# A change to a kernel

A Trainium2 kernel in Tile. Each change is traced through the code before it is run; then its result is given, and at the end why.

## The inputs

From the reference program:

~~~python
D_MODEL = 1024
BATCH = 1
SEQ = 2048
DEPTH = 1
DEC_BATCH = 8
DEC_SEQ = 8
PAST_LEN = 16384
PAGE_SIZE = 128
MIX_WIDTH = D_MODEL
S5_WIDTH = MIX_WIDTH // 2
S5_GROUP = 16
S5_GROUPS = S5_WIDTH // S5_GROUP
S5_STATE = 64
HG_WIDTH = MIX_WIDTH - S5_WIDTH
HG_HEAD_DIM = 128
HG_HEADS = HG_WIDTH // HG_HEAD_DIM
HG_CHUNK = 64
IN_COLS = S5_WIDTH + 4 * HG_WIDTH
D_FF = ((-(-8 * D_MODEL // 3) + 255) // 256) * 256
EPS = 1e-6
DT_MIN = 1e-3
DT_MAX = 1e-1
kernel_name = "hymba_s5_hgrn2_decode_step"
_drawn_inputs = setup_inputs
def setup_inputs(seed: int = 0) -> dict:
    key = jax.random.key(seed)
    ks = jax.random.split(key, 32)
    f32 = jnp.float32
    nrm = lambda k, s, sc: jax.random.normal(k, s, f32) * sc
    n_idx = jnp.arange(S5_STATE, dtype=f32)
    a_re = -0.5 * jnp.exp(nrm(ks[5], (DEPTH, S5_GROUPS, S5_STATE), 0.02))
    a_im = jnp.pi * n_idx + nrm(ks[6], (DEPTH, S5_GROUPS, S5_STATE), 0.01)
    log_dt = jax.random.uniform(ks[7], (DEPTH, S5_GROUPS), f32, math.log(DT_MIN), math.log(DT_MAX))
    return {
        "x_prompt": nrm(ks[0], (BATCH, SEQ, D_MODEL), 1.0),
        "x_sample": nrm(ks[1], (DEC_BATCH, DEC_SEQ, D_MODEL), 1.0),
        "state_s5_re": nrm(ks[2], (DEPTH, DEC_BATCH, S5_GROUPS, S5_STATE), 0.5),
        "state_s5_im": nrm(ks[3], (DEPTH, DEC_BATCH, S5_GROUPS, S5_STATE), 0.5),
        "state_hgrn": nrm(ks[4], (DEPTH, DEC_BATCH, HG_HEADS, HG_HEAD_DIM, HG_HEAD_DIM), 0.5),
        "lb_param": nrm(ks[8], (DEPTH + 1, HG_WIDTH), 0.5),
        "norm_mix": 1.0 + nrm(ks[9], (DEPTH, D_MODEL), 0.02),
        "w_in": nrm(ks[10], (DEPTH, D_MODEL, IN_COLS), D_MODEL ** -0.5),
        "s5_a_re": a_re,
        "s5_a_im": a_im,
        "s5_log_dt": log_dt,
        "s5_b_re": nrm(ks[11], (DEPTH, S5_GROUPS, S5_STATE, S5_GROUP), (2 * S5_GROUP) ** -0.5),
        "s5_b_im": nrm(ks[12], (DEPTH, S5_GROUPS, S5_STATE, S5_GROUP), (2 * S5_GROUP) ** -0.5),
        "s5_c_re": nrm(ks[13], (DEPTH, S5_GROUPS, S5_GROUP, S5_STATE), (2 * S5_STATE) ** -0.5),
        "s5_c_im": nrm(ks[14], (DEPTH, S5_GROUPS, S5_GROUP, S5_STATE), (2 * S5_STATE) ** -0.5),
        "s5_d": nrm(ks[15], (DEPTH, S5_WIDTH), 1.0),
        "s5_w_glu": nrm(ks[16], (DEPTH, S5_WIDTH, S5_WIDTH), S5_WIDTH ** -0.5),
        "hg_norm": 1.0 + nrm(ks[17], (DEPTH, HG_HEAD_DIM), 0.02),
        "w_out": nrm(ks[18], (DEPTH, MIX_WIDTH, D_MODEL), MIX_WIDTH ** -0.5),
        "norm_ffn": 1.0 + nrm(ks[19], (DEPTH, D_MODEL), 0.02),
        "w_gate": nrm(ks[20], (DEPTH, D_MODEL, D_FF), D_MODEL ** -0.5),
        "w_up": nrm(ks[21], (DEPTH, D_MODEL, D_FF), D_MODEL ** -0.5),
        "w_down": nrm(ks[22], (DEPTH, D_FF, D_MODEL), D_FF ** -0.5),
        "norm_final": 1.0 + nrm(ks[23], (D_MODEL,), 0.02),
    }
def setup_inputs(seed=0):
    import zlib
    import numpy as np
    out = dict(_drawn_inputs(seed))
    spreads = {}
    factors = {'s5_a_re': 3.518, 'hg_norm': 6.861, 'norm_ffn': 4.185, 'norm_final': 2.907}
    for name, (base, spread) in spreads.items():
        noise = np.random.default_rng([zlib.crc32(name.encode()), seed]).standard_normal(out[name].shape)
        drawn = base * np.exp(spread * noise) if base else spread * noise
        out[name] = __import__('jax').numpy.asarray(drawn.astype(out[name].dtype))
    for name, factor in factors.items():
        out[name] = (out[name] * factor).astype(out[name].dtype)
    return out
~~~

## The kernel

This version passes the check below. Parts that the changes do not touch are left out, as marked.

~~~python
from contextlib import ExitStack
import numpy as np
import concourse.bass as bass
import concourse.tile as tile
from concourse import mybir
from concourse._compat import with_exitstack
F32 = mybir.dt.float32
F32R = mybir.dt.float32r
I32 = mybir.dt.int32
AF = mybir.ActivationFunctionType
ALU = mybir.AluOpType
AX = mybir.AxisListType
PSUM = bass.MemoryType.PSUM
DRAM = bass.MemoryType.DRAM
P = 128
D = 1024
KD = 8
TP = 2048
NS = 8
TS = 64
TOK = TP + TS
SW = 512
DFF = 2816
NF = DFF // P
EPS = 1e-6
L = 8
NCK = TOK // L
NPAIR = 16
HEADS = 4
GROUPS = [[(0, 512)], [(512, 512)], [(1024, 512)], [(1536, 256), (1792, 320)]]
NB = 4
AW = 576
LEVELS = [1, 2, 4, 8, 16]
PIECE = 1024
def pieces_of(n):
    per = PIECE // n
    return [(k, min(per, KD - k)) for k in range(0, KD, per)]
def host_constants():
# ... lines 39 to 45 left out
    seq = (np.arange(P)[:, None] // 8 % 4 == np.arange(4)[None, :]).astype(np.float32)
# ... lines 47 to 154 left out
def hgrn_constants(e):
    nc = e.nc
    v = nc.vector
    ps = e.ps_h
    with e.tc.tile_pool(name="lbp", bufs=1) as pool:
        raw = pool.tile([12, P], F32, name="lbraw")
        nc.sync.dma_start(raw[0:8, :], e.i["lb_param"].rearrange("l (h d) -> (l h) d", d=P))
        nc.sync.dma_start(raw[8:9, :], e.i["hg_norm"])
        pt = ps.tile([P, 12], F32, tag="h", name="lbt")
        nc.tensor.transpose(pt[:, 0:9], raw[0:9, :], e.ident[0:9, 0:9])
        lt = pool.tile([P, 2, 4], F32, name="lbT")
        v.tensor_copy(lt.rearrange("p a b -> p (a b)"), pt[:, 0:8])
        e.hgn = e.const.tile([P, 1], F32, name="hgn")
# ... lines 168 to 171 left out
        v.tensor_tensor(d, lt, m[:, None, :].to_broadcast([P, 2, 4]), op=ALU.subtract)
        ex = exact_exp(e, pool, d, [P, 2, 4], "lbe")
        s = pool.tile([P, 4], F32, name="lbs")
        v.tensor_tensor(s, ex[:, 0], ex[:, 1], op=ALU.add)
        v.reciprocal(s, s)
        lb = pool.tile([P, 4], F32, name="lb")
        v.tensor_tensor(lb, ex[:, 0], s, op=ALU.mult)
        e.c1 = e.const.tile([P, 4], F32, name="c1")
        e.nc1 = e.const.tile([P, 4], F32, name="nc1")
        e.c2 = e.const.tile([P, 4], F32, name="c2")
# ... lines 182 to 190 stand in the diff
    e.nc.scalar.activation(hi, raw, AF.Copy)
    eng.tensor_tensor(lo, raw, hi.bitcast(F32), op=ALU.subtract)
def k_view(ap, f):
    return ap.rearrange("p (k f) -> p k f", f=f)
def load_unit(e, src, name, eng, keep=None):
    raw = raw_tile(e, name)
    e.nc.sync.dma_start(raw, src)
    hi, lo = wtile(e, name)
    split(e, raw, hi, lo, eng)
    if keep is not None:
        e.nc.sync.dma_start(keep[:, 0], hi.bitcast(F32))
        e.nc.sync.dma_start(keep[:, 1], lo.bitcast(F32))
    return hi, lo
def load_pair(e, src, name, z=PIECE):
    hi, lo = wtile(e, name)
    e.nc.sync.dma_start(hi[:, :z].bitcast(F32), src[:, 0, :z])
    e.nc.sync.dma_start(lo[:, :z].bitcast(F32), src[:, 1, :z])
    return hi, lo
def unit_k(u):
    h, l = (k_view(x, P) for x in u)
    return [(h[:, k], l[:, k]) for k in range(KD)]
def mm3(e, out, whl, xhl, start=True, stop=True, part=None):
    n = len(whl)
    seq = [(k, a, b) for k in range(n) for a in range(2) for b in range(2) if not (a and b)]
    lo, hi = part or (0, len(seq))
    for i in range(lo, hi):
        k, a, b = seq[i]
        e.nc.tensor.matmul(out, whl[k][a], xhl[k][b], start=start and i == 0, stop=stop and i == len(seq) - 1)
def tiles_of(t0, n):
    r = []
    while n > 0:
        w = min(P, n)
        r.append((t0, w))
# ... lines 224 to 244 stand in the diff
    return pr
def row_sums(e, t0, n, name):
    nc = e.nc
# ... lines 248 to 311 stand in the diff
        keep = e.wx_s[4 * h + i]
        if b == 0:
            out.append(load_unit(e, e.i["w_in_u"][4 * c + h], f"{nme}{h}", e.nc.vector, keep))
        else:
            out.append(load_pair(e, keep, f"{nme}{h}_{b}"))
    return out
class Hb:
    pass
def proj_head(e, b, h, op, units, parts=12):
    nc = e.nc
    T0 = GROUPS[b][0][0]
    nm = f"{b}_{h}"
    s_ = Hb()
    s_.vt = e.hpool.tile([P, AW], F32, tag="vt", name=f"vt_{nm}", bufs=1)
    s_.f = e.hpool.tile([P, AW], F32, tag="f", name=f"f_{nm}", bufs=1)
    s_.k = e.hpool.tile([P, AW], F32, tag="k", name=f"k_{nm}")
    s_.q = e.hpool.tile([P, AW], F32, tag="q", name=f"q_{nm}")
    s_.g = e.hpool.tile([P, AW], F32, tag="g", name=f"g_{nm}")
    per = parts // 4
    ng = len(op)
    for i, nme in enumerate("vfqg"):
        wk = unit_k(units[i])
        steps = []
        for t0, n, xk in op:
            ps = e.ps_mm.tile([P, 512], F32, tag="mm", name=f"ps_{nme}{h}_{t0}")
            steps.append((t0, n, xk, ps))
        cuts = [(g, a) for g in range(ng) for a in range(0, 24, 8)] if ng == 1 else [(g, a) for g in range(ng) for a in (0, 12)]
        size = 8 if ng == 1 else 12
        for ci, (gidx, a) in enumerate(cuts):
            t0, n, xk, ps = steps[gidx]
            mm3(e, ps[:, :n], wk, xk, part=(a, a + size))
            if a + size == 24:
                s = slice(t0 - T0, t0 - T0 + n)
                ps = ps[:, :n]
                if nme == "f":
                    nc.scalar.activation(s_.f[:, s], ps, AF.Tanh, scale=0.5)
                    nc.vector.tensor_scalar(s_.k[:, s], s_.f[:, s], e.nc1[:, h:h + 1], e.c1[:, h:h + 1], op0=ALU.mult, op1=ALU.add)
                    nc.vector.tensor_scalar(s_.f[:, s], s_.f[:, s], e.c1[:, h:h + 1], e.c2[:, h:h + 1], op0=ALU.mult, op1=ALU.add)
# ... lines 350 to 357 left out
def hgrn_setup(e):
    nc = e.nc
    e.S = e.hc.tile([P, HEADS, P], F32, name="S")
    e.att = []
    for i in range(2):
        a = e.hc.tile([P, 4, P], F32, name=f"att{i}")
        nc.gpsimd.memset(a, 0.0)
        e.att.append(a)
    e.qm = e.hc.tile([P, 2, 160], F32, name="qm")
    nc.gpsimd.memset(e.qm, 0.0)
def hgrn(e, b, h, s_):
# ... lines 369 to 372 left out
    W = sum(n for _, n in GROUPS[b])
# ... lines 374 to 378 left out
    hs = slice(0, P)
    v = e.hpool.tile([P, 5, P], F32, tag="v", name=f"v_{nm}")
    tl = tiles_of(0, W)
# ... lines 382 to 396 left out
    def parts(sample):
# ... lines 398 to 401 left out
    for pr, cr, n in parts(samp):
# ... lines 403 to 423 left out
    ss = e.hw2.tile([P, 8], F32, tag="ss", name=f"ss_{nm}")
# ... lines 425 to 443 left out
    def sample():
        s0 = raw_tile(e, f"s0_{nm}").rearrange("p (b v) -> p b v", v=P)
# ... lines 446 to 449 left out
        po = e.ps_h.tile([P, 4, P], F32, tag="h", name=f"pos_{nm}")
# ... lines 451 to 482 left out
        for pr, cr, n in parts(sm):
# ... lines 484 to 488 left out
        for _ in sample():
# ... lines 490 to 517 left out
    sall = e.hw.tile([P, 4, P], F32, tag="sall", name=f"sall_{nm}")
# ... lines 519 to 528 left out
    po = e.ps_h.tile([P, 4, P], F32, tag="h", name=f"po_{nm}")
# ... lines 530 to 543 left out
def s5_prep(e):
    nc = e.nc
    v = nc.vector
    G = 32
    with e.tc.tile_pool(name="s5p", bufs=1) as pool, e.tc.tile_pool(name="s5pf", bufs=1) as pf:
        ps = e.ps_h
        def pst(shape, name):
            return ps.tile(shape, F32, tag="h", name=name)
        raw = pool.tile([16, 3, P], F32, name="araw")
# ... lines 553 to 556 left out
        dr = pool.tile([G, 16], F32, name="draw")
# ... lines 558 to 573 left out
        are, aim = av[:, 0], av[:, 1]
# ... lines 575 to 584 left out
        def double(tab, n):
            b = [tab[:, a, n:n + 1].to_broadcast([P, n, 16]) for a in range(2)]
            x1 = t1[:, :n * 16].rearrange("p (a b) -> p a b", b=16)
# ... lines 588 to 599 left out
        v.tensor_tensor(s1, are, are, op=ALU.mult)
# ... lines 601 to 604 left out
        v.tensor_tensor(s1, nr, are, op=ALU.mult)
# ... lines 606 to 608 left out
        v.tensor_tensor(s1, ni, are, op=ALU.mult)
# ... lines 610 to 613 left out
        x1 = t1[:, :256].rearrange("p (a b) -> p a b", b=16)
# ... lines 615 to 620 left out
        for a in range(2):
# ... lines 622 to 624 left out
            pg = pt.rearrange("p t (q g c) -> p t q g c", q=4, g=2)
# ... lines 626 to 643 left out
        for f in range(4):
# ... lines 645 to 667 left out
            x1 = t1[:, :128].rearrange("p (a b) -> p a b", b=16)
            shg = [P, 8, 16]
            v.tensor_tensor(x1, dT[:, 8 * f:8 * f + 8, None].to_broadcast(shg), e.eyec[:, None, :].to_broadcast(shg), op=ALU.mult)
            pr = pst([P, 4, 2, 16], f"ptr{f}")
# ... lines 672 to 676 left out
def s5_states_in(e, io, ps):
    nc = e.nc
    st = io.tile([P, 2, P], F32, tag="st", name="st0")
    for a, nme in enumerate(("state_s5_re", "state_s5_im")):
        nc.sync.dma_start(st[:, a], e.i[nme][0].rearrange("b (q g) n -> (b q) (g n)", g=2))
    stp = ps.tile([P, 2, P], F32, tag="x", name="pst")
    for a in range(2):
        nc.tensor.transpose(stp[:, a], st[:, a], e.ident)
    e.st2 = io.tile([P, 2, NS, NPAIR], F32, name="st2")
    nc.scalar.activation(e.st2.rearrange("p a b q -> p a (b q)"), stp, AF.Copy)
    e.fin = io.tile([P, 2, NS, NPAIR], F32, name="fin")
    e.finp = io.tile([P, 2, NPAIR], F32, name="finp")
# ... lines 689 to 695 left out
    fo = io.tile([P, 2, P], F32, tag="st", name="fo")
# ... lines 697 to 699 left out
    fo2 = io.tile([P, 2, P], F32, tag="st", name="fo2")
# ... lines 701 to 705 left out
    eng.tensor_tensor(t1, prev, ar.to_broadcast(two), op=ALU.mult)
    eng.tensor_tensor(t2, prev, ai.to_broadcast(two), op=ALU.mult)
    eng.tensor_tensor(dst, dst, t1, op=ALU.add)
# ... lines 709 to 720 left out
def s5_v(e, io, ps, f, t):
# ... lines 722 to 730 left out
    tr = io.tile([P, L, 8, 16], F32, tag="cB", name=f"tr{f}")
    nc.gpsimd.memset(tr, 0.0)
    for j in range(L):
        nc.sync.dma_start(tr[0:16 * (j + 1), j], e.ro_s[f, 16 * (7 - j):P])
    for q in range(NQ):
        pv = [ps.tile([P, NCK], F32, tag="x", name=f"pv{f}{q}{a}") for a in range(2)]
# ... lines 737 to 740 left out
        for a in range(2):
            nc.scalar.activation(H[:, a, q, NS + 1:], pv[a][:, NS:], AF.Copy)
            nc.scalar.activation(VS[:, a, q], pv[a][:, :NS], AF.Copy)
        yield
    t.T = io.tile([P, 8, L, 16], F32, tag="T", name=f"T{f}")
    nc.scalar.activation(t.T, tr.rearrange("p j g c -> p g j c"), AF.Copy)
    t.ca = io.tile([P, 2, NQ, 8, 16], F32, tag="cB", name=f"cal{f}")
    nc.sync.dma_start(t.ca, e.ca_s[f])
    Hb_ = H[:, :, :, NS + 1:].rearrange("p a q (b i) -> p a q b i", i=16)
    t1 = io.tile([P, 2, 15, 15], F32, tag="t1", name=f"t1{f}")
    t2 = io.tile([P, 2, 15, 15], F32, tag="t2", name=f"t2{f}")
    A = e.a8[:, :, :, qs]
# ... lines 753 to 760 left out
    for q in range(NQ):
        s5_update(eng, Hb_[:, :, q, 1:16, 0:15], Hb_[:, :, q, 0:15, 15:16].to_broadcast([P, 2, 15, 15]),
                  A[:, 0, None, 1:16, q][:, :, None, :], A[:, 1, None, 1:16, q][:, :, None, :], [P, 15, 15], t1, t2)
    tv = [io.tile([P, 2, NQ, NS], F32, tag=f"tv{x}", name=f"tv{x}{f}") for x in range(2)]
    s5_update(nc.gpsimd, VS, H[:, :, :, 0:NS], a1[0], a1[1], [P, NQ, NS], *tv)
    nc.gpsimd.tensor_copy(e.fin[:, :, :, qs].rearrange("p a b q -> p a q b"), VS)
    nc.gpsimd.tensor_copy(e.finp[:, :, qs], H[:, :, :, NCK])
# ... lines 768 to 775 stand in the diff
        for a in range(2):
            for g in range(2):
                r = slice(g * 64, g * 64 + 64)
# ... lines 779 to 789 stand in the diff
        for _ in s5_v(e, io, ps, f, t):
            yield
        if f < 3:
            nxt = s5_load(e, io, f + 1)
        for _ in range(gaps):
            yield
        for _ in s5_y(e, io, ps, f, t):
            yield
        if f < 3:
            t = nxt
    s5_states_out(e, io, ps)
    yield
def glu_load(e, pool):
    nc = e.nc
    wr = pool.tile([P, 4, SW], F32, name="gwr")
    wh = pool.tile([P, 4, SW], F32R, name="gwh")
    wl = pool.tile([P, 4, SW], F32R, name="gwl")
    nc.sync.dma_start(wr, e.i["s5_w_glu"][0].rearrange("(k p) f -> p k f", p=P))
    nc.scalar.activation(wh, wr, AF.Copy)
    nc.gpsimd.tensor_tensor(wl, wr, wh.bitcast(F32), op=ALU.subtract)
    return wh, wl
def glu(e, pool, ps, w):
    nc = e.nc
    wh, wl = w
    NB_ = 44
    W = NB_ * L
    for n0 in range(0, NCK, NB_):
        g = pool.tile([P, 4, L, NB_], F32, tag="gg", name=f"gg{n0}")
        for k in range(4):
            nc.sync.dma_start(g[:, k], e.g_s[k * P:(k + 1) * P, :, n0:n0 + NB_])
        hi = pool.tile([P, 4, L, NB_], F32R, tag="ghi", name=f"ghi{n0}")
        lo = pool.tile([P, 4, L, NB_], F32R, tag="glo", name=f"glo{n0}")
        nc.scalar.activation(hi, g, AF.Copy)
        nc.gpsimd.tensor_tensor(lo, g, hi.bitcast(F32), op=ALU.subtract)
        for f in range(4):
            pz = ps.tile([P, 512], F32, tag="x", name=f"pz{n0}_{f}")
            mm3(e, pz[:, :W], [(wh[:, k, f * P:(f + 1) * P], wl[:, k, f * P:(f + 1) * P]) for k in range(4)],
                [(hi[:, k].rearrange("p j n -> p (j n)"), lo[:, k].rearrange("p j n -> p (j n)")) for k in range(4)])
            th = pool.tile([P, NB_, L], F32, tag="th", name=f"th{n0}_{f}", bufs=2)
            nc.scalar.activation(th, pz[:, :W].rearrange("p (j n) -> p n j", j=L), AF.Tanh, scale=0.5)
            nc.vector.tensor_scalar(th, th, 0.5, 0.5, op0=ALU.mult, op1=ALU.add)
            nc.vector.tensor_tensor(th, th, g[:, f].rearrange("p j n -> p n j"), op=ALU.mult)
            rows = slice(f * P, (f + 1) * P)
            fl = th.rearrange("p n j -> p (n j)")
            if n0 == 0:
                nc.sync.dma_start(e.y_s[rows, TP:TOK], fl[:, :TS])
                nc.sync.dma_start(e.y_s[rows, 0:W - TS], fl[:, TS:])
            else:
                nc.sync.dma_start(e.y_s[rows, n0 * L - TS:n0 * L - TS + W], fl)
            yield
def cols(x, b, gi):
    t0, n = GROUPS[b][gi]
    o = t0 - GROUPS[b][0][0]
# ... lines 843 to 849 stand in the diff
        pcs = pieces_of(n)
        op = []
# ... lines 852 to 858 stand in the diff
    yield x1
    for d in range(KD):
        u = unit_k(load_unit(e, e.i["w_out_u"][d], f"wo{d}_{b}", nc.gpsimd))
        for gi, (t0, n, yk) in enumerate(y):
            ps = e.ps_mm.tile([P, 512], F32, tag="mm", name=f"po{d}_{t0}")
            mm3(e, ps[:, :n], u, yk)
            nc.vector.tensor_tensor(cols(x1, b, gi)[:, d], cols(x1, b, gi)[:, d], ps[:, :n], op=ALU.add)
# ... lines 866 to 872 stand in the diff
            nc.scalar.activation(acc, x[:, 0:2], AF.Square)
            continue
        sq = raw_tile(e, f"sq_{name}_{j}")[:, :2 * n].rearrange("p (k t) -> p k t", t=n)
        nc.scalar.activation(sq, x[:, j:j + 2], AF.Square)
        nc.vector.tensor_tensor(acc, acc, sq, op=ALU.add)
    tl = tiles_of(0, n)
    ss = e.ps_x.tile([P, 4], F32, tag="x", name=f"ss_{name}")
# ... lines 880 to 893 stand in the diff
            raw = raw_tile(e, f"h{t0}_{j}")[:, :nk * n].rearrange("p (k t) -> p k t", t=n)
# ... lines 895 to 912 stand in the diff
                nc.vector.scalar_tensor_tensor(raw[:, i], x[:, k + i], e.gain[:, 2 * KD + k + i:2 * KD + k + i + 1], pr[:, :n],
                                               op0=ALU.mult, op1=ALU.mult)
            nc.sync.dma_start(fm(e.o["yT"], k, 2, t0, n), raw)
def ffn(e, b, op, x1):
    nc = e.nc
# ... lines 918 to 927 stand in the diff
                xc = cols(x1, b, gi)[:, d]
                nc.vector.tensor_tensor(xc, xc, ps[:, :n], op=ALU.add)
            if d == 3:
                yield
    for f0 in range(0, NF, G):
        hs = []
        for f in range(f0, f0 + G):
            hh = e.hp.tile([P, AW], F32R, tag="hh", name=f"hh{f}_{b}")
            hl = e.hp.tile([P, AW], F32R, tag="hl", name=f"hl{f}_{b}")
            ss = []
            wg = unit_k(load_unit(e, e.i["w_gate_u"][f], f"wg{f}_{b}", nc.gpsimd))
            for t0, n, xk in op:
                pg = e.ps_mm.tile([P, 512], F32, tag="mm", name=f"pg{f}_{t0}")
                mm3(e, pg[:, :n], wg, xk)
                s = e.hp.tile([P, 512], F32, tag="s", name=f"s{f}_{t0}")
                nc.scalar.activation(s[:, :n], pg[:, :n], AF.Silu)
                ss.append(s)
            yield
            if pend is not None and f == f0:
                for _ in down(*pend):
                    yield
                yield
            wu = unit_k(load_unit(e, e.i["w_up_u"][f], f"wu{f}_{b}", nc.gpsimd))
            for (t0, n, xk), s in zip(op, ss):
                pu = e.ps_mm.tile([P, 512], F32, tag="mm", name=f"pu{f}_{t0}")
                mm3(e, pu[:, :n], wu, xk)
                nc.vector.tensor_tensor(s[:, :n], s[:, :n], pu[:, :n], op=ALU.mult)
                o = slice(t0 - T0, t0 - T0 + n)
                nc.scalar.activation(hh[:, o], s[:, :n], AF.Copy)
                nc.gpsimd.tensor_tensor(hl[:, o], s[:, :n], hh[:, o].bitcast(F32), op=ALU.subtract)
            wd = load_unit(e, e.i["w_down"][0, f * P:(f + 1) * P, :], f"wd{f}_{b}", nc.gpsimd)
# ... lines 959 to 966 stand in the diff
    i = 0
    while n is None or i < n:
        try:
            r = next(gen)
        except StopIteration:
            return r, True
        i += 1
    return r, False
@with_exitstack
def body(ctx, tc, ins, outs, scratch=None, stop=9):
    e = Env()
    e.tc, e.nc, e.i, e.o = tc, tc.nc, ins, outs
    nc = e.nc
    e.const = ctx.enter_context(tc.tile_pool(name="const", bufs=1))
    dr = ctx.enter_context(tc.tile_pool(name="dram", bufs=1, space=DRAM))
    e.u_s = dr.tile([SW, L, NCK], F32, name="u_s")
    e.g_s = dr.tile([SW, L, NCK], F32, name="g_s")
    e.y_s = dr.tile([D, TOK], F32, name="y_s")
# ... lines 985 to 1119 stand in the diff
OUTS = [("yT", (D, TOK)), ("s5_re_prompt", (1, 1, 32, 64)),
        ("s5_im_prompt", (1, 1, 32, 64)), ("hgrn_prompt", (1, 1, 4, 128, 128)), ("s5_re_sample", (1, 8, 32, 64)),
        ("s5_im_sample", (1, 8, 32, 64)), ("hgrn_sample", (1, 8, 4, 128, 128))]
def tiled(w):
    n = w.shape[1] // P
    return np.ascontiguousarray(w.reshape(KD, P, n, P).transpose(2, 1, 0, 3).reshape(n, P, KD * P))
def layouts(inputs):
    a = {n: np.ascontiguousarray(inputs[n]) for n in INS}
    rows = np.concatenate([np.asarray(inputs["x_prompt"])[0], np.asarray(inputs["x_sample"]).reshape(TS, D)])
    a["xr"] = np.ascontiguousarray(rows)
    a["xT"] = np.ascontiguousarray(rows.T)
    for n, k in (("w_in_u", "w_in"), ("w_out_u", "w_out"), ("w_gate_u", "w_gate"), ("w_up_u", "w_up")):
        a[n] = tiled(np.asarray(inputs[k])[0])
    gains = [np.asarray(g).reshape(KD, P).T for g in (inputs["norm_mix"], inputs["norm_ffn"], inputs["norm_final"])]
# ... lines 1134 to 1136 left out
def kernel(**inputs):
# ... lines 1138 to 1149 left out
    y = (np.ascontiguousarray(yT[:, :TP].T).reshape(1, TP, D), np.ascontiguousarray(yT[:, TP:].T).reshape(NS, TS // NS, D))
    return y + tuple(o[n] for n, _ in OUTS[1:])
~~~

## The check

Each version is built for the chip and then run in the instruction-level simulator with its race detector on. The run must end, and the outputs must be finite and agree with the reference within bounds. A version can fail by a data race, a semaphore race, a deadlock, NaN or inf, wrong values, a read of memory that it has not written, or a refusal by the build. The simulator fills memory that was never written with NaN and refuses most reads of bytes that still belong to an earlier tile. Tile gives a tile its slot at its first write; tiles of one tag take their slots in the order in which the code first writes them, while other ready work may be reordered; a deadlock over slots is found when the kernel is built.

## Change 1, to the kernel above

~~~diff
--- before.py
+++ after.py
@@ -182,9 +182,12 @@
         v.tensor_scalar(e.c1, lb, -0.5, 0.5, op0=ALU.mult, op1=ALU.add)
         v.tensor_scalar(e.nc1, lb, 0.5, -0.5, op0=ALU.mult, op1=ALU.add)
         v.tensor_scalar(e.c2, lb, 0.5, 0.5, op0=ALU.mult, op1=ALU.add)
-def wtile(e, name):
-    return (e.pairs.tile([P, PIECE], F32R, tag="hi", name=f"h_{name}"),
-            e.pairs.tile([P, PIECE], F32R, tag="lo", name=f"l_{name}"))
+def wtile(e, name, pool=None):
+    pool = e.units if pool is None else pool
+    return (pool.tile([P, PIECE], F32R, tag="hi", name=f"h_{name}"),
+            pool.tile([P, PIECE], F32R, tag="lo", name=f"l_{name}"))
+def optile(e, name, j):
+    return wtile(e, name, e.ops if j < 4 else e.ops9)
 def raw_tile(e, name):
     return e.raws.tile([P, PIECE], F32, tag="raw", name=f"r_{name}")
 def split(e, raw, hi, lo, eng):
@@ -224,21 +227,25 @@
         t0 += w
         n -= w
     return r
-def inv_rms(e, ss, tiles, name):
-    nc = e.nc
+def parts_of(tiles):
     nt = len(tiles)
-    st = e.small.tile([P, 2, 4], F32, tag="st", name=f"st_{name}")
     full = sum(1 for t in tiles if t[1] == P)
     parts = [(P, 0, full)] if full else []
     if full < nt:
         parts.append((tiles[-1][1], full, nt))
-    for rows, a, b in parts:
-        nc.vector.tensor_scalar(st[:rows, 0, a:b], ss[:rows, a:b], 1.0 / D, EPS, op0=ALU.mult, op1=ALU.add)
-        nc.gpsimd.tensor_tensor(st[:rows, 1, a:b], st[:rows, 0, a:b], e.mhalf[:rows, 0:b - a], op=ALU.pow)
+    return parts
+def inv_rms(e, ss, tiles, r, name):
+    nc = e.nc
+    st = e.small.tile([P, 4], F32, tag="st", name=f"st_{name}")
+    for rows, a, b in parts_of(tiles):
+        nc.vector.tensor_scalar(st[:rows, a:b], ss[:rows, a:b], 1.0 / D, EPS, op0=ALU.mult, op1=ALU.add)
+        nc.gpsimd.tensor_tensor(r[:rows, a:b], st[:rows, a:b], e.mhalf[:rows, 0:b - a], op=ALU.pow)
+def spread(e, r, tiles, name):
+    nc = e.nc
     dg = e.diag.tile([P, 4, P], F32, tag="dg", name=f"dg_{name}")
-    for rows, a, b in parts:
+    for rows, a, b in parts_of(tiles):
         nc.vector.tensor_tensor(dg[:rows, a:b], e.ident[:rows, None, :].to_broadcast([rows, b - a, P]),
-                                st[:rows, 1, a:b, None].to_broadcast([rows, b - a, P]), op=ALU.mult)
+                                r[:rows, a:b, None].to_broadcast([rows, b - a, P]), op=ALU.mult)
     pr = e.ps_x.tile([P, 512], F32, tag="x", name=f"rr_{name}")
     for j, (o, w) in enumerate(tiles):
         nc.tensor.matmul(pr[:, o:o + w], e.ones[:w], dg[:w, j, :w], start=True, stop=True)
@@ -248,64 +255,52 @@
     tl = tiles_of(0, n)
     ss = e.small.tile([P, 4], F32, tag="ss", name=f"ssr_{name}")
     for j, (o, w) in enumerate(tl):
-        x = raw_tile(e, f"xr_{name}_{j}")
+        x = e.rows.tile([P, D], F32, tag="row", name=f"xr_{name}_{j}")
         nc.sync.dma_start(x[:w], e.i["xr"][t0 + o:t0 + o + w, :])
         nc.scalar.activation(x[:w], x[:w], AF.Square, accum_out=ss[:w, j:j + 1])
-    return ss, tl
+    return ss
 def fm(ap, k, nk, t0, n):
     return ap[k * P:(k + nk) * P, t0:t0 + n].rearrange("(k p) t -> p k t", p=P)
-def piece_id(b, gi, j):
-    return 4 * b + (2 if gi else 0) + j
-def pass_u(e, b, units):
-    nc = e.nc
-    for gi, (t0, n) in enumerate(GROUPS[b]):
-        pcs = pieces_of(n)
-        op = [wtile(e, f"x{t0}_{j}") for j in range(len(pcs))]
-        subs = [(0, 256), (256, 256)] if t0 == 0 else [(0, n)]
-        for s0, m in subs:
-            ss, tl = row_sums(e, t0 + s0, m, f"u{t0 + s0}")
-            pr = inv_rms(e, ss, tl, f"u{t0 + s0}")
-            for j, (k, nk) in enumerate(pcs):
-                raw = raw_tile(e, f"x{t0}_{s0}_{j}")[:, :nk * m].rearrange("p (k t) -> p k t", t=m)
-                nc.sync.dma_start(raw, fm(e.i["xT"], k, nk, t0 + s0, m))
-                for i in range(nk):
-                    nc.vector.scalar_tensor_tensor(raw[:, i], raw[:, i], e.gain[:, k + i:k + i + 1], pr[:, :m],
-                                                   op0=ALU.mult, op1=ALU.mult)
-                hi, lo = (x[:, :nk * n].rearrange("p (k t) -> p k t", t=n)[:, :, s0:s0 + m] for x in op[j])
-                split(e, raw, hi, lo, nc.gpsimd if j % 2 else nc.vector)
-            xk = op_k(op, pcs, n, s0, m)
-            for f in range(4):
-                if len(units) == f:
-                    units.append(load_unit(e, e.i["w_in_u"][f], f"u{f}", nc.gpsimd))
-                ps = e.ps_mm.tile([P, 512], F32, tag="mm", name=f"ps_u{f}_{t0}_{s0}")
-                mm3(e, ps[:, :m], unit_k(units[f]), xk)
-                us = e.upool.tile([P, L, 512 // L], F32, tag="us", name=f"us_{t0}_{s0}_{f}")
-                nc.scalar.activation(us[:, :, :m // L], ps[:, :m].rearrange("p (n j) -> p j n", j=L), AF.Copy)
-                dst = e.u_s[f * P:(f + 1) * P]
-                a = t0 + s0
-                np_ = (min(a + m, TP) - a) // L
-                nc.sync.dma_start(dst[:, :, NS + a // L:NS + a // L + np_], us[:, :, :np_])
-                if a + m > TP:
-                    nc.sync.dma_start(dst[:, :, 0:NS], us[:, :, np_:m // L])
-        for j in range(len(pcs)):
-            d = e.hx_s[piece_id(b, gi, j)]
-            z = pcs[j][1] * n
-            nc.sync.dma_start(d[:, 0, :z], op[j][0][:, :z].bitcast(F32))
-            nc.sync.dma_start(d[:, 1, :z], op[j][1][:, :z].bitcast(F32))
-def op_k(op, pcs, n, s0=0, m=None):
-    m = n if m is None else m
+def op_k(op, pcs, n):
     out = []
     for (hi, lo), (k, nk) in zip(op, pcs):
         h, l = (x[:, :nk * n].rearrange("p (k t) -> p k t", t=n) for x in (hi, lo))
-        out += [(h[:, i, s0:s0 + m], l[:, i, s0:s0 + m]) for i in range(nk)]
+        out += [(h[:, i], l[:, i]) for i in range(nk)]
     return out
-def load_op(e, b):
-    out = []
-    for gi, (t0, n) in enumerate(GROUPS[b]):
-        pcs = pieces_of(n)
-        op = [load_pair(e, e.hx_s[piece_id(b, gi, j)], f"o{t0}_{j}", pcs[j][1] * n) for j in range(len(pcs))]
-        out.append((t0, n, op_k(op, pcs, n)))
-    return out
+def op_norm(e, t0, n, r, name):
+    nc = e.nc
+    pr = spread(e, r, tiles_of(0, n), name)
+    pcs = pieces_of(n)
+    op = []
+    for j, (k, nk) in enumerate(pcs):
+        flat = raw_tile(e, f"x{name}_{j}")[:, :nk * n]
+        raw = flat.rearrange("p (k t) -> p k t", t=n)
+        nc.sync.dma_start(raw, fm(e.i["xT"], k, nk, t0, n))
+        for i in range(nk):
+            nc.vector.scalar_tensor_tensor(raw[:, i], raw[:, i], e.gain[:, k + i:k + i + 1], pr[:, :n],
+                                           op0=ALU.mult, op1=ALU.mult)
+        hi, lo = wtile(e, f"x{name}_{j}", e.ops)
+        split(e, flat, hi[:, :nk * n], lo[:, :nk * n], nc.gpsimd if j % 2 else nc.vector)
+        op.append((hi, lo))
+    return (t0, n, op_k(op, pcs, n))
+def u_prep(e, gi, t0, n):
+    r = e.rcol[:, gi]
+    inv_rms(e, row_sums(e, t0, n, f"u{t0}"), tiles_of(0, n), r, f"u{t0}")
+    return op_norm(e, t0, n, r, f"u{t0}")
+def u_mm(e, op, units):
+    nc = e.nc
+    t0, n, xk = op
+    for f in range(4):
+        ps = e.ps_mm.tile([P, 512], F32, tag="mm", name=f"ps_u{f}_{t0}")
+        mm3(e, ps[:, :n], unit_k(units[f]), xk)
+        us = e.upool.tile([P, L, 512 // L], F32, tag="us", name=f"us_{t0}_{f}")
+        nc.scalar.activation(us[:, :, :n // L], ps[:, :n].rearrange("p (n j) -> p j n", j=L), AF.Copy)
+        dst = e.u_s[f * P:(f + 1) * P]
+        np_ = (min(t0 + n, TP) - t0) // L
+        nc.sync.dma_start(dst[:, :, NS + t0 // L:NS + t0 // L + np_], us[:, :, :np_])
+        if t0 + n > TP:
+            nc.sync.dma_start(dst[:, :, 0:NS], us[:, :, np_:n // L])
+FLAT = [(t0, n) for g in GROUPS for t0, n in g]
 def head_units(e, b, h):
     out = []
     for i, (nme, c) in enumerate((("v", 3), ("f", 2), ("q", 1), ("g", 4))):
@@ -768,8 +763,9 @@
     yield
 def s5_y(e, io, ps, f, t):
     nc = e.nc
-    yb = io.tile([P, 8, NCK], F32, tag="yb", name=f"yb{f}")
     for q in range(4):
+        if q % 2 == 0:
+            yb = io.tile([P, 4, NCK], F32, tag="yb", name=f"yb{f}{q}")
         pys = [ps.tile([P, NCK], F32, tag="x", name=f"py{f}{q}{g}") for g in range(2)]
         for g in range(2):
             nc.tensor.matmul(pys[g], t.T[:, 2 * q + g].rearrange("p j c -> p (j c)"), t.u[:, 2 * q + g], start=True, stop=False)
@@ -779,11 +775,13 @@
                 nc.tensor.matmul(pys[g], t.ca[r, a, q].rearrange("p k c -> p (k c)"), t.H[r, a, q, 0:NCK],
                                  start=False, stop=a == 1)
         for g in range(2):
-            nc.scalar.activation(yb[:, 2 * q + g], pys[g], AF.Gelu_apprx_tanh)
+            nc.scalar.activation(yb[:, 2 * (q % 2) + g], pys[g], AF.Gelu_apprx_tanh)
+        if q % 2:
+            r0 = f * P + (q - 1) * 32
+            for j in range(L):
+                dst = e.g_s[r0:r0 + 64, j].rearrange("(g c) n -> c g n", c=16)
+                nc.sync.dma_start(dst, yb[j * 16:(j + 1) * 16])
         yield
-    for j in range(L):
-        dst = e.g_s[f * P:(f + 1) * P, j].rearrange("(g c) n -> c g n", c=16)
-        nc.sync.dma_start(dst, yb[j * 16:(j + 1) * 16])
 def s5_all(e, io, ps, gaps):
     t = s5_load(e, io, 0)
     for f in range(4):
@@ -843,7 +841,7 @@
     return x[:, :, o:o + n]
 def mix(e, b):
     nc = e.nc
-    x1 = e.x1pool.tile([P, KD, AW], F32, tag="x1", name=f"x1_{b}")
+    x1 = e.x1[b % 2].tile([P, KD, AW], F32, tag="x1", name=f"x1_{b}")
     y = []
     for gi, (t0, n) in enumerate(GROUPS[b]):
         nc.sync.dma_start(cols(x1, b, gi), fm(e.i["xT"], 0, KD, t0, n))
@@ -852,7 +850,7 @@
         for j, (k, nk) in enumerate(pcs):
             raw = raw_tile(e, f"y{t0}_{j}")[:, :nk * n]
             nc.sync.dma_start(raw.rearrange("p (k t) -> p k t", t=n), fm(e.y_s, k, nk, t0, n))
-            hi, lo = wtile(e, f"y{t0}_{j}")
+            hi, lo = optile(e, f"y{t0}_{j}", j + 2 * gi)
             split(e, raw, hi[:, :nk * n], lo[:, :nk * n], nc.vector if j % 2 else nc.gpsimd)
             op.append((hi, lo))
         y.append((t0, n, op_k(op, pcs, n)))
@@ -866,7 +864,7 @@
         yield x1
 def fm_norm(e, x, n, name):
     nc = e.nc
-    acc = raw_tile(e, f"sq_{name}")[:, :2 * n] if 2 * n <= PIECE else None
+    acc = raw_tile(e, f"sq_{name}")[:, :2 * n]
     acc = acc.rearrange("p (k t) -> p k t", t=n)
     for j in range(0, KD, 2):
         if j == 0:
@@ -880,14 +878,15 @@
     for j, (o, w) in enumerate(tl):
         for a in range(2):
             nc.tensor.matmul(ss[:w, j:j + 1], acc[:, a, o:o + w], e.ones[:, 0:1], start=a == 0, stop=a == 1)
-    return ss, tl
+    return ss
 def norm2(e, b, x1):
     nc = e.nc
     out = []
     for gi, (t0, n) in enumerate(GROUPS[b]):
         x = cols(x1, b, gi)
-        ss, tl = fm_norm(e, x, n, f"f{t0}")
-        pr = inv_rms(e, ss, tl, f"f{t0}")
+        r = e.small.tile([P, 4], F32, tag="r", name=f"r_f{t0}")
+        inv_rms(e, fm_norm(e, x, n, f"f{t0}"), tiles_of(0, n), r, f"f{t0}")
+        pr = spread(e, r, tiles_of(0, n), f"f{t0}")
         pcs = pieces_of(n)
         op = []
         for j, (k, nk) in enumerate(pcs):
@@ -895,18 +894,21 @@
             for i in range(nk):
                 nc.vector.scalar_tensor_tensor(raw[:, i], x[:, k + i], e.gain[:, KD + k + i:KD + k + i + 1], pr[:, :n],
                                                op0=ALU.mult, op1=ALU.mult)
-            hi, lo = wtile(e, f"h{t0}_{j}")
+            hi, lo = optile(e, f"h{t0}_{j}", j + 2 * gi)
             flat = raw.rearrange("p k t -> p (k t)")
             split(e, flat, hi[:, :nk * n], lo[:, :nk * n], nc.vector if j % 2 else nc.gpsimd)
             op.append((hi, lo))
         out.append((t0, n, op_k(op, pcs, n)))
     return out
-def final(e, b, x1):
+def final(e, b, x1, only=None):
     nc = e.nc
     for gi, (t0, n) in enumerate(GROUPS[b]):
+        if only is not None and gi != only:
+            continue
         x = cols(x1, b, gi)
-        ss, tl = fm_norm(e, x, n, f"z{t0}")
-        pr = inv_rms(e, ss, tl, f"z{t0}")
+        r = e.small.tile([P, 4], F32, tag="r", name=f"r_z{t0}")
+        inv_rms(e, fm_norm(e, x, n, f"z{t0}"), tiles_of(0, n), r, f"z{t0}")
+        pr = spread(e, r, tiles_of(0, n), f"z{t0}")
         for k in range(0, KD, 2):
             raw = raw_tile(e, f"z{t0}_{k}")[:, :2 * n].rearrange("p (k t) -> p k t", t=n)
             for i in range(2):
@@ -918,10 +920,12 @@
     T0 = GROUPS[b][0][0]
     G = 2
     pend = None
-    def down(hs, f0):
+    def down(hs, f0, only=None):
         for d in range(KD):
             ds = slice(d * P, d * P + P)
             for gi, (t0, n) in enumerate(GROUPS[b]):
+                if only is not None and gi != only:
+                    continue
                 o = slice(t0 - T0, t0 - T0 + n)
                 ps = e.ps_d.tile([P, 512], F32, tag="d", name=f"pd{f0}_{t0}_{d}")
                 mm3(e, ps[:, :n], [(w[0][:, ds], w[1][:, ds]) for _, _, w in hs], [(hh[:, o], hl[:, o]) for hh, hl, _ in hs])
@@ -959,8 +963,14 @@
             hs.append((hh, hl, wd))
             yield
         pend = (hs, f0)
-    for _ in down(*pend):
-        yield
+    if b < NB - 1:
+        for _ in down(*pend):
+            yield
+    else:
+        for gi in range(len(GROUPS[b])):
+            for _ in down(*pend, only=gi):
+                yield
+            final(e, b, x1, gi)
     yield
 def run(gen, n=None):
     r = None
@@ -985,135 +995,147 @@
     e.bst_s = dr.tile([4, P, 2, 4, P], F32, name="bst_s")
     e.ca_s = dr.tile([4, P, 2, 4, 8, 16], F32, name="ca_s")
     e.ro_s = dr.tile([4, P, 8, 16], F32, name="ro_s")
-    e.hx_s = [dr.tile([P, 2, PIECE], F32, name=f"hx_s{i}") for i in range(17)]
     e.wx_s = [dr.tile([P, 2, PIECE], F32, name=f"wx_s{i}") for i in range(16)]
     e.mhalf = e.const.tile([P, 8], F32, name="mhalf")
     nc.gpsimd.memset(e.mhalf, -0.5)
     e.ones = e.const.tile([P, P], F32, name="ones")
     nc.gpsimd.memset(e.ones, 1.0)
+    e.rcol = e.const.tile([P, 5, 4], F32, name="rcol")
+    e.a8 = e.const.tile([P, 2, 17, 16], F32, name="a8")
+    e.gain = e.const.tile([P, 3 * KD], F32, name="gain")
     e.small = ctx.enter_context(tc.tile_pool(name="small", bufs=3))
     e.diag = ctx.enter_context(tc.tile_pool(name="diag", bufs=1))
-    with ExitStack() as ch:
-        e.raws = ch.enter_context(tc.tile_pool(name="raw1", bufs=4))
-        e.pairs = ch.enter_context(tc.tile_pool(name="pair1", bufs=12))
-        e.ps_mm = ch.enter_context(tc.tile_pool(name="psm", bufs=2, space=PSUM))
-        e.ps_h = ch.enter_context(tc.tile_pool(name="psh", bufs=3, space=PSUM))
-        e.ps_tr = ch.enter_context(tc.tile_pool(name="pst", bufs=1, space=PSUM))
-        e.ps_x = ch.enter_context(tc.tile_pool(name="psx", bufs=2, space=PSUM))
+    e.ops = ctx.enter_context(tc.tile_pool(name="ops", bufs=8))
+    e.ps_mm = ctx.enter_context(tc.tile_pool(name="psm", bufs=2, space=PSUM))
+    e.ps_x = ctx.enter_context(tc.tile_pool(name="psx", bufs=2, space=PSUM))
+    rt = ExitStack()
+    e.hc = rt.enter_context(tc.tile_pool(name="hc", bufs=1, side="right"))
+    e.hpool = rt.enter_context(tc.tile_pool(name="hp", bufs=2, side="right"))
+    e.hw2 = rt.enter_context(tc.tile_pool(name="hw2", bufs=2, side="right"))
+    e.hw = rt.enter_context(tc.tile_pool(name="hw", bufs=1, side="right"))
+    e.raws = rt.enter_context(tc.tile_pool(name="raw1", bufs=3, side="right"))
+    e.units = rt.enter_context(tc.tile_pool(name="unit1", bufs=5, side="right"))
+    e.ps_h = rt.enter_context(tc.tile_pool(name="psh", bufs=3, space=PSUM, side="right"))
+    e.ps_tr = rt.enter_context(tc.tile_pool(name="pst", bufs=1, space=PSUM, side="right"))
+    with ExitStack() as c1:
+        e.upool = c1.enter_context(tc.tile_pool(name="up", bufs=3))
+        e.rows = c1.enter_context(tc.tile_pool(name="rows", bufs=2))
         load_constants(e)
-        e.gain = e.const.tile([P, 3 * KD], F32, name="gain")
         nc.sync.dma_start(e.gain, e.i["gains"])
-        e.hc = ch.enter_context(tc.tile_pool(name="hc", bufs=1))
-        e.hpool = ch.enter_context(tc.tile_pool(name="hp", bufs=2))
-        e.hw2 = ch.enter_context(tc.tile_pool(name="hw2", bufs=2))
-        e.hw = ch.enter_context(tc.tile_pool(name="hw", bufs=1))
-        with ExitStack() as c1:
-            a8p = None
-            e.upool = c1.enter_context(tc.tile_pool(name="up", bufs=3))
-            units = []
-            pass_u(e, 0, units)
-            hgrn_constants(e)
-            e.a8 = e.const.tile([P, 2, 17, 16], F32, name="a8")
-            s5_prep(e)
-            for b in range(1, NB):
-                pass_u(e, b, units)
-        hgrn_setup(e)
-        io = tc.tile_pool(name="s5io", bufs=1)
-        pi = io.__enter__()
-        s5_states_in(e, pi, e.ps_x)
-        s5 = s5_all(e, pi, e.ps_x, S5_GAP)
-        gl = None
-        chains = []
-        ops = {0: load_op(e, 0)}
-        hbs = [(b, h) for b in range(NB) for h in range(HEADS)]
-        nxt = head_units(e, 0, 0)
-        def side(n):
-            nonlocal s5, gl
-            for _ in range(n):
-                if s5 is not None:
-                    if run(s5, 1)[1]:
-                        s5 = None
-                        io.__exit__(None, None, None)
-                        gp = ch.enter_context(tc.tile_pool(name="glu", bufs=1))
-                        gl = glu(e, gp, e.ps_x, glu_load(e, gp))
-                elif gl:
-                    if run(gl, 1)[1]:
-                        gl = False
-                        return
-        def chain_step(i):
-            if 0 <= i < len(chains) and chains[i] is not None:
-                if run(chains[i], 1)[1]:
-                    chains[i] = None
-        for w, (b, h) in enumerate(hbs):
-            units = nxt
-            pg = proj_head(e, b, h, ops[b], units)
-            p = 0
-            hb = None
-            while True:
-                r, done = run(pg, 1)
+        units = [load_unit(e, e.i["w_in_u"][f], f"u{f}", nc.gpsimd) for f in range(2)]
+        seq = [3, 4, 2, 1, 0]
+        uop = {}
+        for i, gi in enumerate(seq):
+            uop[gi] = u_prep(e, gi, *FLAT[gi])
+            if i == 0:
+                units += [load_unit(e, e.i["w_in_u"][f], f"u{f}", nc.gpsimd) for f in range(2, 4)]
+                hgrn_constants(e)
+            if i:
+                u_mm(e, uop[seq[i - 1]], units)
+            if i == 1:
+                s5_prep(e)
+        u_mm(e, uop[0], units)
+    hgrn_setup(e)
+    io = tc.tile_pool(name="s5io", bufs=1, reuse_waits="tile")
+    pi = io.__enter__()
+    s5_states_in(e, pi, e.ps_x)
+    ops = {0: [uop[0]], 1: [uop[1]]}
+    hbs = [(b, h) for b in range(NB) for h in range(HEADS)]
+    nxt = head_units(e, 0, 0)
+    chains = []
+    got = {}
+    def sides():
+        for _ in s5_all(e, pi, e.ps_x, S5_GAP):
+            yield
+        io.__exit__(None, None, None)
+        gpool = tc.tile_pool(name="glu", bufs=1, reuse_waits="tile")
+        gp = gpool.__enter__()
+        for _ in glu(e, gp, e.ps_x, glu_load(e, gp)):
+            yield
+        gpool.__exit__(None, None, None)
+        e.x1 = [ctx.enter_context(tc.tile_pool(name="x1a", bufs=1, reuse_waits="tile"))]
+        old = e.raws, e.units
+        m = [tc.tile_pool(name=n, bufs=k, reuse_waits="tile") for n, k in (("mraw", 4), ("munit", 2))]
+        mine = [x.__enter__() for x in m]
+        mx = mix(e, 0)
+        while True:
+            e.raws, e.units = mine
+            x1, done = run(mx, 1)
+            if done:
+                break
+            got["x1"] = x1
+            e.raws, e.units = old
+            yield
+        got["op"] = norm2(e, 0, got["x1"])
+        e.raws, e.units = old
+        for x in m[::-1]:
+            x.__exit__(None, None, None)
+        yield
+    side = sides()
+    def chain_step(i):
+        if 0 <= i < len(chains) and chains[i] is not None:
+            if run(chains[i], 1)[1]:
+                chains[i] = None
+    for w, (b, h) in enumerate(hbs):
+        units = nxt
+        p = 0
+        for hb in proj_head(e, b, h, ops[b], units):
+            if p == 4 and w + 1 < len(hbs):
+                nxt = head_units(e, *hbs[w + 1])
+            if p == 4 and h == 1 and b in (1, 2):
+                ops[b + 1] = [op_norm(e, t0, n, e.rcol[:, FLAT.index((t0, n))], f"h{t0}") for t0, n in GROUPS[b + 1]]
+            if p in EARLY:
+                chain_step(w - 2)
+            if p in LATE:
+                chain_step(w - 1)
+            run(side, 1)
+            p += 1
+        while w >= 2 and chains[w - 2] is not None:
+            chain_step(w - 2)
+        chains.append(hgrn(e, b, h, hb))
+    n = len(hbs)
+    while any(c is not None for c in chains):
+        chain_step(n - 2)
+        run(side, 1)
+        chain_step(n - 1)
+        run(side, 1)
+    run(side)
+    rt.close()
+    e.x1.append(ctx.enter_context(tc.tile_pool(name="x1b", bufs=1, reuse_waits="tile")))
+    e.raws = ctx.enter_context(tc.tile_pool(name="raw2", bufs=4, reuse_waits="tile"))
+    e.units = ctx.enter_context(tc.tile_pool(name="unit2", bufs=NUNITS, reuse_waits="tile"))
+    e.ops9 = ctx.enter_context(tc.tile_pool(name="ops9", bufs=1, reuse_waits="tile"))
+    e.hp = ctx.enter_context(tc.tile_pool(name="hp2", bufs=3, reuse_waits="tile"))
+    e.ps_d = ctx.enter_context(tc.tile_pool(name="psd2", bufs=4, space=PSUM, reuse_waits="tile"))
+    x1, op = got["x1"], got["op"]
+    last = None
+    for b in range(NB):
+        ff = ffn(e, b, op, x1)
+        mg = mix(e, b + 1) if b + 1 < NB else None
+        i = 0
+        nx = None
+        while True:
+            if run(ff, 1)[1]:
+                break
+            i += 1
+            if i == 4 and last is not None:
+                final(e, *last)
+                last = None
+            if mg is not None and i >= MIX_AT:
+                r, done = run(mg, 1)
+                if r is not None:
+                    nx = r
                 if done:
-                    break
-                hb = r
-                if w + 1 < len(hbs) and p == 4:
-                    nb_, nh = hbs[w + 1]
-                    nxt = head_units(e, nb_, nh)
-                    if nb_ not in ops:
-                        ops[nb_] = load_op(e, nb_)
-                if p in EARLY:
-                    chain_step(w - 2)
-                if p in LATE:
-                    chain_step(w - 1)
-                side(1)
-                p += 1
-            while w >= 2 and chains[w - 2] is not None:
-                chain_step(w - 2)
-            chains.append(hgrn(e, b, h, hb))
-        n = len(hbs)
-        while any(c is not None for c in chains):
-            chain_step(n - 2)
-            side(1)
-            chain_step(n - 1)
-            side(1)
-        while s5 is not None or gl not in (None, False):
-            side(1)
-    with ExitStack() as c2:
-        e.raws = c2.enter_context(tc.tile_pool(name="raw2", bufs=4))
-        e.pairs = c2.enter_context(tc.tile_pool(name="pair2", bufs=16))
-        e.x1pool = c2.enter_context(tc.tile_pool(name="x1", bufs=2))
-        e.hp = c2.enter_context(tc.tile_pool(name="hp2", bufs=3))
-        e.ps_mm = c2.enter_context(tc.tile_pool(name="psm2", bufs=3, space=PSUM))
-        e.ps_x = c2.enter_context(tc.tile_pool(name="psx2", bufs=2, space=PSUM))
-        e.ps_d = c2.enter_context(tc.tile_pool(name="psd2", bufs=3, space=PSUM))
-        x1, _ = run(mix(e, 0))
-        op = norm2(e, 0, x1)
-        last = None
-        for b in range(NB):
-            ff = ffn(e, b, op, x1)
-            mg = mix(e, b + 1) if b + 1 < NB else None
-            i = 0
-            nx = None
-            while True:
-                if run(ff, 1)[1]:
-                    break
-                i += 1
-                if i == 4 and last is not None:
-                    final(e, *last)
-                    last = None
-                if mg is not None and i >= MIX_AT:
-                    r, done = run(mg, 1)
-                    if r is not None:
-                        nx = r
-                    if done:
-                        mg = None
-                        nop = norm2(e, b + 1, nx)
-            last = (b, x1)
-            if b + 1 < NB:
-                x1, op = nx, nop
-        final(e, *last)
+                    mg = None
+                    nop = norm2(e, b + 1, nx)
+        last = (b, x1)
+        if b + 1 < NB:
+            x1, op = nx, nop
+NUNITS = 8
 S5_GAP = 28
 EARLY = (0, 2, 3, 5, 6, 8)
 LATE = (1, 3, 5, 7, 9, 11)
-MIX_AT = 46
+MIX_AT = 30
 INS = ["state_s5_re", "state_s5_im", "state_hgrn", "lb_param",
        "s5_a_re", "s5_a_im", "s5_log_dt", "s5_b_re", "s5_b_im", "s5_c_re", "s5_c_im", "s5_d", "s5_w_glu",
        "hg_norm", "w_down"]
~~~

### Trace

1. The diff in order.
   - `wtile` takes a pool (default `e.units`), and `optile` picks `e.ops` for j < 4, else `e.ops9`.
   - `inv_rms` is divided into `inv_rms` (writes `r`) and `spread` (writes `dg` and PSUM `rr`).
   - `row_sums` uses the new `rows` pool. `pass_u` and the `hx_s` spill and reload give way to `op_norm`, `u_prep` and `u_mm`.
   - `s5_y` halves `yb`.
   - `mix`, `norm2` and `final` change pools and tags; `final` and `down` gain `only`.
   - `body` gets new pool lifetimes, right-side pools, a `sides()` generator that runs `mix(e, 0)` early, and phase-2 pools with `NUNITS = 8`. `MIX_AT` goes from 46 to 30.

2. Names. `e.rcol`, `e.a8` and `e.gain` are allocated before use, and the gains DMA precedes the first `op_norm`. `r = e.rcol[:, gi]` is written by `inv_rms` for gi 3, 4, 2, 1, 0. The later reads use `FLAT.index((t0, n))`: 2 for block 2, 3 and 4 for block 3. For n = 320 the tiles are 128, 128, 64, so column 2 is written and read for 64 rows only. The same `parts_of` produces both, so no unwritten bytes are read.

3. `units`. Two are loaded first and two more at i = 0, before the first `u_mm` at i = 1. Four are held of five slots. `head_units` then takes four more as the old ones finish. This closes.

4. `s5_y`. For q = 0, 1 the slots `2*(q%2)+g` are 0..3, and the store at q = 1 starts at `f*P + 0` with 64 rows; for q = 3 it starts at `f*P + 64`. Four groups of 16 channels make 64 rows, and each `yb` is complete before its DMA. The indices agree with the old layout.

5. `ops` slots in the first pass. Pieces: n = 512 gives 4, n = 256 gives 2, n = 320 gives 3. Preparations 3, 4, 2 take 2+3+4 = 9, and the ninth follows `u_mm` of 3. Preparation 1 brings 13, after `u_mm` of 4. Preparation 0 brings 17, after `u_mm` of 2. Blocks 1 and 0 stay resident, 8 of 8.

6. Does the load for block 3 lock? At b = 2, h = 1, p = 4, five pieces are wanted while block 2 holds four. The fifth waits until the last projection of block 2. Those matmuls do not need it, and two other `raw` slots remain, so the suspicion ends as a delay.

7. Does `mix(e, 0)` inside `sides()` find slots? Steps of `s5_all`: the visible yields are 4 + 1 in `s5_v`, 28 gaps and 4 in `s5_y`, so 37 × 4 + 1 = 149. `glu` gives 6 × 4 = 24, so 173. Call 174 emits the y operands. Heads 0 to 11 use 12 steps each if every cut yields, 144; the yield line of `proj_head` is left out. Call 174 then falls inside block 3, whose five operand pieces are live. The y pieces make nine for eight slots, so y3 waits for the last projection of block 3.
   `po0` writes its first product from y0 and holds one of two `mm` slots, and `po1` on the next step takes the other. The next projection's `mm` tile then has no slot, while y3 waits for that projection. That is a possible slot cycle, resting on the unseen yield count.

8. Space in phase 2, per partition in bytes, since all these pools are open together after `rt.close()`:
   - `ops`: 8 × 2 × 4096 = 65536.
   - `x1a` and `x1b`: 2 × 8 × 576 × 4 = 36864.
   - `raw2`: 4 × 4096 = 16384.
   - `unit2`: 8 × 2 × 4096 = 65536.
   - `ops9`: 2 × 4096 = 8192.
   - `hp2`: 3 × (2304 + 2304 + 2048) = 19968.
   - Sum: 212480.
   - `diag`: 4 × 128 × 4 = 2048. `ones`: 512. `ident`, whose rows broadcast against 128 columns: 512. `a8`: 2 × 17 × 16 × 4 = 2176. `gain` 96 and `rcol` 80.
   - Total: at least 217904, before `small`, `eyec`, `c1` and the rest.

9. The limit. The Trainium skill's SBUF page gives 224 KiB active less 16 KiB of descriptor scratch, about 208 KiB usable, which is 212992 bytes. The excess is at least 4912 bytes. Cross-check against the passing code: 16 pairs, 131072, plus 36864, 16384 and 19968 is 204288. With `diag` and the constants it is about 209500, which fits. The change has 8 + 8 + 1 = 17 pairs, 8192 more, which cannot fit. The freed phase-1 pools are closed and do not matter, and `mraw` and `munit` are closed too.

10. PSUM banks. Phase 1: `psm` 2, `psx` 2, `psh` 3, `pst` 1, so 8. Phase 2: 2 + 2 + 4 = 8. Both fit.

11. The tail of `ffn`. For b = 3, `down(only=0)` then `final(…, 0)`, then the same for gi = 1. `x1` columns for gi 0 are complete before their normalisation. For i = 4, `last` is earlier than b, so no block is finalised twice. This holds.

12. Weighing. The space overflow rests on printed shapes and the stated capacity and occurs on every schedule. The slot cycle of step 7 would also stop the build but leans on left-out yields. The forecast is a refusal for lack of SBUF space in the phase-2 pools, with the slot deadlock as the main alternative.

Verdict before the run: the build refuses it (chance of passing: 14 in 100).

### Result

The version deadlocked.

~~~text
DeadlockException: Deadlock detected!
Tile h_f3_3_8408 (needed by I-8410, InstDMACopy from kernel.py::209) is waiting for a slot of tag 'hi' of pool 'unit1' (bufs=5); all of that tag's slots are held by h_f2_3_7516, h_g2_3_7524, h_q2_3_7520, h_v2_3_7512, h_v3_3_8404.
Tile l_f3_3_8409 (needed by I-8411, InstDMACopy from kernel.py::210) is waiting for a slot of tag 'lo' of pool 'unit1' (bufs=5); all of that tag's slots are held by l_f2_3_7517, l_g2_3_7525, l_q2_3_7521, l_v2_3_7513, l_v3_3_8405.
Tile sall_3_2_9486 (needed by I-9487, InstTensorCopy from kernel.py::515) is waiting for a slot of tag 'sall' of pool 'hw' (bufs=1); all of that tag's slots are held by sall_3_1_9084.
Tile x1_2_13510 (needed by I-13511, InstDMACopy from kernel.py::847) is waiting for a slot of tag 'x1' of pool 'x1a' (bufs=1); all of that tag's slots are held by x1_0_7965.
Tile h_y0_3_7987 (needed by I-7989, InstActivation from kernel.py::194) is waiting for a slot of tag 'hi' of pool 'ops' (bufs=8); all of that tag's slots are held by h_xh1536_0_5408, h_xh1536_1_5418, h_xh1792_0_5434, h_xh1792_1_5443, h_xh1792_2_5451, h_y0_0_7969, h_y0_1_7975, h_y0_2_7981.
Tile h_wo2_0_8127 (needed by I-8129, InstActivation from kernel.py::194) is waiting for a slot of tag 'hi' of pool 'munit' (bufs=2); all of that tag's slots are held by h_wo0_0_8005, h_wo1_0_8050.
Tile ps_v2_1536_8085 (needed by I-8087, InstMatmult from kernel.py::221) is waiting for a slot of tag 'mm' of pool 'psm' (bufs=2); all of that tag's slots are held by po0_0_8009, po1_0_8054.
Tile r_wo5_0_8358 (needed by I-8359, InstDMACopy from kernel.py::200) is waiting for a slot of tag 'raw' of pool 'mraw' (bufs=4); all of that tag's slots are held by r_wo2_0_8125, r_wo3_0_8204, r_wo4_0_8274, r_y0_3_7985.
If the tiles on a line above must be live at the same time, raise bufs= for their tag or give some of them another tag.
  line 1167, in kernel: with tile.TileContext(nc, schedule_with_timeline_sim=True) as tc:
~~~

## Trying a fix

Step 7 found this cycle. `h_y0_3` is its y3, refused by `ops` at bufs=8. `po0_0` and `po1_0` fill `psm` at bufs=2, and `ps_v2_1536` is the projection tile shut out. The repair must put every projection's `mm` tile ahead of `po0`.

~~~diff
--- before.py
+++ after.py
@@ -1067,4 +1067,6 @@
             e.raws, e.units = old
             yield
+            while len(chains) < len(hbs):
+                yield
         got["op"] = norm2(e, 0, got["x1"])
         e.raws, e.units = old
~~~

The first `next` of `mix(e, 0)` still issues the loads early. `po0` now follows the last projection, so `mm` tiles drain before it and `h_y0_3` gets a slot. The wait ends because `chains` reaches 16 before the closing loop. No tile or bank is added. The main risk is the space excess of step 9, which the deadlock may have hidden; the message's phase-2 tile `x1_2` suggests, without proving, that the pools were laid out. Chance of passing: 70 in 100.

The patched version passed the check.

The run confirms that the deadlock is gone and that the space excess of step 9 refuses nothing, though it was not run on a chip. The patch cures the fault. It moves the `w_out` loads and first products after every projection in code order. "The repair must put every projection's `mm` tile ahead of `po0`" is too strong: the first `po` tiles could take a PSUM tag that no projection needs.

## Why change 1 failed

The deciding rule is the stated one that tiles of one tag are first written in code order: when tiles that cannot finish hold every slot of a tag, each later tile of that tag waits for them. Before the change, `run(mix(e, 0))` came only after every projection, with pools of its own, so no output of `mix` could stand ahead of a projection it depended on.

On a chip. The build stops while the instructions are being ordered, so no program exists and nothing reaches a chip.

The trace in hindsight. Step 7 found the exact cycle, then closed it as "a possible slot cycle". Its count of 12 steps for each of heads 0 to 11 agrees with `cuts`, since their blocks have one group. It did not count the steps inside block 3: with two groups `cuts` has 4 entries, so a block 3 head likely takes 16 steps. Call 174 is then step 14 of head 1, and calls 175 and 176 issue `po0` and `po1` just before head 2. That assumes a yield per cut, on a left-out line; even without it, the five pieces and two `mm` slots were printed.

Steps 9 and 12 were wrong: "8192 more, which cannot fit". Step 8's sum of 217904 bytes recounts correctly, but step 9 set it against the skill page's approximate 208 KiB as a hard limit. The patched version keeps the same pools and builds, so that figure did not bound this build. Step 12 ranked this inference above the traced cycle.

To carry over. When a generator that fills an operand pool is interleaved with work still holding that pool, check whether its outputs, in PSUM or SBUF, share a tag with the work that must finish first. If, in code order, outputs waiting for an operand whose slot that work holds take every slot of the tag before a tile that the work still needs, the build deadlocks.
